# A change to a kernel

A Trainium2 kernel in raw Bass. Each change is traced through the code before it is run; then its result is given, and at the end why.

## The inputs

From the reference program:

~~~python
D_MODEL = 2048
BATCH = 1
SEQ = 256
DEPTH = 1
GRID_W = 64
CTX_LEN = 256
EPS = 1e-6
A_WIDTH = D_MODEL // 2
A_HEAD = 64
A_HEADS = A_WIDTH // A_HEAD
A_DECAY_RANK = 64
A_ICLR_RANK = 64
A_LN_EPS = 64e-5
B_WIDTH = D_MODEL // 2
B_HEADS = 4
B_KEY = B_WIDTH // 2
B_DK = B_KEY // B_HEADS
B_DV = B_WIDTH // B_HEADS
B_GATE_RANK = 16
B_GATE_NORM = 16.0
B_CHUNK = 64
IN_SIZES = (3 * A_WIDTH, A_WIDTH, 2 * A_DECAY_RANK, 2 * A_ICLR_RANK,
            B_KEY, B_KEY, B_WIDTH, B_WIDTH, 2 * B_GATE_RANK, D_MODEL, D_MODEL)
P_IN = 3 * A_WIDTH + A_WIDTH + 2 * A_DECAY_RANK + 2 * A_ICLR_RANK + 2 * B_KEY + 2 * B_WIDTH + 2 * B_GATE_RANK + 2 * D_MODEL
_first_inputs = first_inputs
_narrow_inputs = first_inputs
DEPTH_2 = 2
HEAD_DIM = 128
ROPE_THETA = 10000.0
NORM_EPS = 1e-6
A_HEADS_2 = 8
A_WIDTH_2 = A_HEADS_2 * HEAD_DIM
DIL_CONFIGS = ((128, 1), (512, 4), (2048, 16))
B_VDIM = 2 * HEAD_DIM
B_WIDTH_2 = B_HEADS * B_VDIM
Q_BLOCK = 128
C_HEADS = D_MODEL // HEAD_DIM
def setup_inputs(seed=0):
    out = dict(first_inputs(seed))
    for name, value in second_inputs(seed + 1).items():
        if name != "x":
            out[name + "_2"] = value
    return out
def setup_inputs(seed=0):
    import zlib
    import numpy as np
    out = dict(_drawn_inputs(seed))
    spreads = {}
    factors = {'norm_ab_2': 4.393, 'subln_ab_2': 8.0, 'norm_c_2': 8.0, 'final_norm_2': 2.84}
    for name, (base, spread) in spreads.items():
        noise = np.random.default_rng([zlib.crc32(name.encode()), seed]).standard_normal(out[name].shape)
        drawn = base * np.exp(spread * noise) if base else spread * noise
        out[name] = __import__('jax').numpy.asarray(drawn.astype(out[name].dtype))
    for name, factor in factors.items():
        out[name] = (out[name] * factor).astype(out[name].dtype)
    return out
~~~

## The kernel

This version passes the check below. Parts that the changes do not touch are left out, as marked.

~~~python
import itertools
import math
from contextlib import ExitStack
import concourse.bass as bass
from concourse import mybir
F32 = mybir.dt.float32
F32R = mybir.dt.float32r
ALU = mybir.AluOpType
ACT = mybir.ActivationFunctionType
AX = mybir.AxisListType
P = 128
T = 256
# ... lines 13 to 17 left out
C = 64
# ... lines 19 to 21 left out
GH = 4
# ... lines 23 to 30 left out
S_MERGE = S_GLA + U_GLA * GH
# ... lines 32 to 45 left out
for _name, _w in (("norm_g", KT), ("b_mod", 48), ("final_g", KT), ("norm_ab", KT), ("norm_c", KT),
                  ("final_norm", KT), ("b_norm_g", 2), ("subln", 2), ("gk_b", 8), ("lam", 4), ("cond", 32)):
    PV[_name] = slice(_n, _n + _w)
# ... lines 49 to 52 left out
CN = {}
_n = 0
for _name, _w in (("ident", P), ("mean", P), ("head", P), ("keep", 512), ("strict", 2 * C), ("incl", 2 * C),
                  ("one", 4 * C), ("merge", 4 * C), ("last", 2 * C), ("eye", C), ("gmask", 2 * P)):
    CN[_name] = slice(_n, _n + _w)
    _n += _w
NCN = _n
CN2 = {"cos": slice(0, 512), "sin": slice(512, 1024), "dil": slice(1024, 1024 + 384), "caus": slice(1408, 1408 + 384)}
NCN2 = 1408 + 384
def build(nc, stream, narrow, xT, par, pair_par, gk_w, consts, consts2, outT):
    ctx = ExitStack()
    with ctx:
# ... lines 65 to 81 left out
        ps = ctx.enter_context(nc.psum_tensor("ps", [P, 8, 512], F32))
# ... lines 83 to 86 left out
            def wait(self, eng, value):
                eng.wait_ge(self.sem, value + self.base)
# ... lines 89 to 136 left out
        def split_lo(pool, slot, s):
# ... lines 138 to 142 left out
            nc.gpsimd.tensor_tensor(wlo[slot], raw[slot], whi[slot].bitcast(F32), ALU.subtract).then_inc(lo_done, 1)
# ... lines 144 to 173 left out
        both = slice(0, 2)
# ... lines 175 to 190 left out
        W = work_stack.enter_context(nc.sbuf_tensor("W", [P, WORK], F32))
# ... lines 192 to 195 left out
        sq = W[:, 9728:9728 + 2048].rearrange("p (b s t) -> p b s t", b=4, s=2)
# ... lines 197 to 249 left out
        def sp_start(sp):
            for n in range(4):
                k = slice(n * KT // 4, (n + 1) * KT // 4)
# ... lines 253 to 287 left out
        def pe_norm(pe, k):
            pe.wait_ge(s_sqd if k % 2 else s_sqa, k // 2 + 1)
            j = k % 4
            nc.tensor.matmul(ps[32 * j:32 * j + 32, 7, :], meanw[:, 0:32], sq[:, j], start=k < 4, stop=k >= KT - 4)\
# ... lines 292 to 344 left out
        def dve_group_mod(dve, q):
            dve.wait_ge(s_turn, q + 1)
            bias = pv[:, PV["b_mod"]].unsqueeze(2).broadcast_to([P, 48, 2])
            rows = ps[:, 6, 0:4 * KT].rearrange("p (n c) -> p n c", c=2)
            g = pv[:, PV["norm_g"]].unsqueeze(2).broadcast_to([P, KT, 2])
            for half in range(2):
                n = slice(KT * half + GT * q, KT * half + GT * q + GT)
                nc.vector.tensor_tensor(mod_v[:, n, :], rows[:, n, :], bias[:, n, :], ALU.add).then_inc(s_mod, 1)
            dve.wait_ge(s_mod, 2 * q + 2)
            n, kk = slice(KT + GT * q, KT + GT * q + GT), slice(GT * q, GT * q + GT)
# ... lines 355 to 361 left out
        def dve_hl(dve, k):
            for s in range(2):
                dve.wait_ge(s_xn, 2 * k + s + 1)
                dve.wait_ge(s_hhi, 2 * k + s + 1)
                nc.vector.scalar_tensor_tensor(alo[:, s, k, :], xin[:, s, k, :], mod_v[:, k, s:s + 1],
                                               ahi[:, s, k, :].bitcast(F32), ALU.add, ALU.subtract).then_inc(s_hlo, 1)
# ... lines 368 to 370 left out
        def act_mod(act):
            for k in range(0, KT, 2):
# ... lines 373 to 376 left out
                nc.scalar.activation(sq[:, k % 4], xin[:, :, k, :], ACT.Square).then_inc(s_sqa, 1)
# ... lines 378 to 400 left out
        def dve_mod(dve):
            for k in range(1, KT, 2):
# ... lines 403 to 406 left out
                nc.vector.tensor_tensor(sq[:, k % 4], xin[:, :, k, :], xin[:, :, k, :], ALU.mult).then_inc(s_sqd, 1)
# ... lines 408 to 423 left out
        def pe_lora(pe, kt):
            half, k = kt // UK, kt % UK
            ends = dict(start=kt == 0, stop=False), dict(start=False, stop=kt == KT - 1)
# ... lines 427 to 430 left out
            cols = slice(NARROW * k, NARROW * k + P)
            nc.tensor.matmul(ps[:, 4, :], nhi[:, half, cols], ahi[:, :, kt, :], **ends[0])
            nc.tensor.matmul(ps[:, 4, :], nhi[:, half, cols], alo[:, :, kt, :], start=False, stop=False)
            ins = nc.tensor.matmul(ps[:, 4, :], nlo[:, half, cols], ahi[:, :, kt, :], **ends[1])
# ... lines 435 to 437 left out
            for t in range(2):
                out, slot = ps[:, 2 + t, :], 2 * half + t
                nc.tensor.matmul(out, whi[slot][:, k, :], ahi[:, :, kt, :], **ends[0])
                nc.tensor.matmul(out, whi[slot][:, k, :], alo[:, :, kt, :], start=False, stop=False)
                ins = nc.tensor.matmul(out, wlo[slot][:, k, :], ahi[:, :, kt, :], **ends[1])
# ... lines 443 to 453 left out
        def pool_narrow(pool, n):
            pool.wait_ge(nhi_done, n + 1)
            nc.gpsimd.tensor_tensor(nlo[:, n, 0:NW], nraw[n], nhi[:, n, 0:NW].bitcast(F32), ALU.subtract).then_inc(nlo_done, 1)
# ... lines 457 to 463 left out
        def area(cols):
            a = place[0]
            place[0] += cols
            assert place[0] <= WORK, place[0]
            return W[:, a:a + cols]
# ... lines 469 to 478 left out
        TA, CW = MB, YY
# ... lines 480 to 511 left out
        keep = cns[:, CN["keep"]]
        ORDER = ((4, 5, 6, 7, 0, 1, 2, 3), (7, 6, 5, 4, 3, 2, 1, 0))
        LEVELS = 5
        names = ("pst_in:16 hp:3 pad_k:2 pad_v:2 pad_r:1 conv_k:12 conv_v:12 conv_r:9 kk:1 kksq:1 "
                 "nrm_mm:1 lnn:1 rsn:1 kkn_ok:1 lora_mm:4 tw_ok:2 ta_ok:2 logw:1 cw:2 exps:2 ar_ok:4 dec_ok:3 "
                 "be1:1 be_ok:1 kd:1 kd2:1 ka_ok:1 rho_ok:1 bon1:1 bon_ok:1 zc:1 tz:1 z_ok:1 bonus_mm:1 bonp_ok:1 "
                 "prod_b:1 prod_a:1 prod_k:2 prod_q:2 ev_mb:2 ev_x1:2 ev_x:2 ev_mk:2 ev_q:2 "
                 "t_mm:10 xt_ev:10 y_mm:9 y_ev:9 x_mm:8 x_up:8 xtf_mm:1 xtf:2 "
                 "bt_mm:2 kt_mm:2 vt_mm:1 bt_ok:2 kt_ok:2 vt_ok:1 rhs_mm:8 rhs_ev:8 u_mm:8 u_ev:8 s_mm:7 st_ok:13 "
                 "kept:12 rho_mm:4 taken:7 out_mm:1 ys1:1 ys_ok:1 mean_mm:1 dev_ok:1 dsq:1 var_mm:1 lnv:1 rsv:1 y1:1 y2:1 pair_done:1 "
# ... lines 522 to 533 left out
        def side(n):
            return slice(C * n, C * n + C)
        def quarter(n, d):
            return slice(C * n + H * d, C * n + H * d + H)
        def cell(h, a, b=0):
            o = (h * 4 + a * 2 + b) * C
            return slice(o, o + C)
        def chunk(c):
            return slice(C * c, C * c + C)
        H = C // 2
        def cell_x(d, h, a, e):
            o = (((h * 2 + a) * 2 + d) * 2 + e) * C
            return slice(o, o + C)
# ... lines 547 to 608 left out
        def both_ways(q):
            for d in range(2):
                c = ORDER[d][q]
# ... lines 612 to 617 left out
        def pe_inverse(pe, i, feed):
# ... lines 619 to 687 left out
            def to_tokens(lv):
# ... lines 689 to 699 left out
                else:
                    R["ev_q"].wait(pe, i * 2 + 2)
                    R["conv_v"].wait(pe, i * 12 + 12)
                    turned(vc).then_inc(R["vt_mm"].sem, 1)
# ... lines 704 to 769 left out
        def pe_scan(pe, i, feed):
# ... lines 771 to 775 left out
            def taken_in(q):
                for d, h, tile, b, a, e, cols in both_ways(q):
                    ins = nc.tensor.matmul(ps[side(e), 2 + h, 0:C], MK[side(b), d, cell(h, a, e)], VT[side(b), tile, side(h)],
                                           start=True, stop=q == 0, skip_group_check=True)
                return ins
            fills = FILL if j < PAIRS else FILL_LAST
            R["vt_ok"].wait(pe, i + 1)
# ... lines 783 to 787 left out
            for q in range(8):
                old = ST[:, q % 2]
                if q:
                    R["taken"].wait(pe, i * 7 + q)
                    R["st_ok"].wait(pe, i * 13 + 2 * q - 1)
                    apart(pe)
                    for d, h, tile, b, a, e, cols in both_ways(q):
                        ins = nc.tensor.matmul(ps[side(e), 2 + h, 0:C], AL[side(h), d, cols], old[side(h), d],
                                               start=False, stop=True, skip_group_check=True)
# ... lines 797 to 808 left out
                if q >= 4:
                    for d, h, tile, b, a, e, cols in both_ways(q):
                        ins = nc.tensor.matmul(ps[side(h), 6 + d, cols], old[side(h), d], RHO[side(h), d, cols],
                                               start=q == 4, stop=False, skip_group_check=True)
                    ins.then_inc(R["rho_mm"].sem, 1)
                if q < 7:
                    for d, h, tile, b, a, e, cols in both_ways(q):
                        nc.tensor.matmul(ps[side(h), 4 + d, 0:C], KTK[side(b), d, tile, side(h)], VT[side(b), tile, side(h)],
                                         start=True, stop=False, skip_group_check=True)
# ... lines 818 to 823 left out
                if q < 7:
                    for d, h, tile, b, a, e, cols in both_ways(q):
                        ins = nc.tensor.matmul(ps[side(h), 4 + d, 0:C], BT[side(b), d, tile, side(h)], UU[side(b), side(h)],
                                               start=False, stop=True, skip_group_check=True)
                    ins.then_inc(R["s_mm"].sem, 1)
                    taken_in(q + 1).then_inc(R["taken"].sem, 1)
                if q >= 4:
                    R["rho_mm"].wait(pe, i * 4 + q - 3)
                    apart(pe)
                    for d, h, tile, b, a, e, cols in both_ways(q):
                        nc.tensor.matmul(ps[side(h), 6 + d, cols], VT[side(b), tile, side(h)], BKR5[side(b), h, 1, d, tile],
                                         start=False, stop=False, skip_group_check=True)
                        ins = nc.tensor.matmul(ps[side(h), 6 + d, cols], UU[side(b), side(h)], BKR5[side(b), h, 0, d, tile],
                                               start=False, stop=q == 7, skip_group_check=True)
# ... lines 838 to 929 left out
        def act_inverse(act, i):
# ... lines 931 to 942 left out
            R["z_ok"].wait(act, i)
# ... lines 944 to 982 left out
            nc.scalar.activation(zs, zt, ACT.Tanh, scale=0.5).then_inc(R["tz"].sem, 1)
            turned(5, 0)
            R["vt_mm"].wait(act, i + 1)
            nc.scalar.activation(VT, ps[:, 7, :].rearrange("p (c f) -> p c f", c=4), ACT.Copy).then_inc(R["vt_ok"].sem, 1)
            turned(5, 1)
        def act_scan(act, i):
# ... lines 989 to 995 left out
            def kept(q):
                R["st_ok"].wait(act, i * 13 + 2 * q - 1)
# ... lines 998 to 1077 left out
        def dve_lo(dve, j, n):
# ... lines 1079 to 1082 left out
            nc.vector.tensor_tensor(low, raw[s % RING], high.bitcast(F32), ALU.subtract).then_inc(lo_done, 1)
        def eight(v):
            return v.rearrange("p (c t) -> p c t", c=8)
        def bc8(mask):
            return mask.unsqueeze(1).broadcast_to([P, 8, C])
# ... lines 1088 to 1120 left out
        def dve_decay(dve, j):
# ... lines 1122 to 1125 left out
            nc.vector.tensor_tensor_scan(CW[:, 0, :], keep, TW[:, 0, :], 0.0, ALU.mult, ALU.add).then_inc(R["cw"].sem, 1)
            nc.vector.tensor_tensor_scan(CW[:, 1, ::-1], keep, TW[:, 1, ::-1], 0.0, ALU.mult, ALU.add)\
# ... lines 1128 to 1132 left out
        def dve_conv_v(dve, j):
            if j:
                R["vt_mm"].wait(dve, j)
# ... lines 1136 to 1140 left out
        def dve_key_lo(dve, j):
            R["ksh"].wait(dve, j + 1)
            nc.vector.tensor_tensor(key_lo, halves[j % 2], key_hi.bitcast(F32), ALU.subtract).then_inc(R["ksl"].sem, 1)
# ... lines 1144 to 1147 left out
        def dve_beta(dve, j):
# ... lines 1149 to 1152 left out
            nc.vector.scalar_tensor_tensor(BE, TA, 1.0, kkn.unsqueeze(1).broadcast_to([P, 2, 512]), ALU.add, ALU.mult)\
# ... lines 1154 to 1162 left out
        def dve_keyed_ways(dve, j):
            R["kd"].wait(dve, j + 1)
            nc.vector.tensor_tensor(TA, TA, kc.unsqueeze(1).broadcast_to([P, 2, 512]), ALU.mult).then_inc(R["kd2"].sem, 1)
# ... lines 1166 to 1169 left out
        def dve_alpha(dve, j):
# ... lines 1171 to 1174 left out
            for d in range(2):
                at, before = (slice(1, C), slice(0, C - 1)) if d == 0 else (slice(0, C - 1), slice(1, C))
                nc.vector.scalar_tensor_tensor(eight(AL[:, d, :])[:, :, at], eight(CW[:, d, :])[:, :, before], -1.0,
                                               k8[:, :, at], ALU.mult, ALU.mult).then_inc(R["ar_ok"].sem, 1)
                edge = slice(0, 1) if d == 0 else slice(C - 1, C)
                nc.vector.tensor_scalar(eight(AL[:, d, :])[:, :, edge], k8[:, :, edge], -1.0, None, ALU.mult)\
                    .then_inc(R["ar_ok"].sem, 1)
        def dve_rho(dve, j):
            DECS = decays[j % 2]
            R["conv_r"].wait(dve, j * 9 + 9)
            nc.vector.tensor_tensor(halves[j % 2].rearrange("p (d t) -> p d t", d=2), CW[:, :, 0:T],
                                    rc.unsqueeze(1).broadcast_to([P, 2, T]), ALU.mult).then_inc(R["rho_ok"].sem, 1)
            ends = eight(CW[:, 0, :])[:, :, C - 1]
            nc.vector.tensor_copy(DECS[:, 0:4, 0], ends[:, 4:8]).then_inc(R["dec_ok"].sem, 1)
            nc.vector.tensor_copy(DECS[:, 4:8, 0], ends[:, 0:4]).then_inc(R["dec_ok"].sem, 1)
# ... lines 1190 to 1206 left out
        def dve_gated(dve, i):
# ... lines 1208 to 1210 left out
            nc.vector.scalar_tensor_tensor(ydev, ydev, pp[:, PP["ln_g"]:PP["ln_g"] + 1], yrs, ALU.mult, ALU.mult)\
                .then_inc(R["y1"].sem, 1)
            R["y1"].wait(dve, i + 1)
# ... lines 1214 to 1217 left out
            R["z_ok"].wait(dve, i + 1)
# ... lines 1219 to 1222 left out
        def dve_inverse(dve, i, conv_v):
# ... lines 1224 to 1226 left out
            def one_head(h):
                return slice(2 * h * P, 2 * h * P + 2 * P)
            def masked(out, bank, h, mask, signal):
                nc.vector.tensor_tensor(out[:, :, one_head(h)].rearrange("p d (c t) -> p d c t", c=4),
                                        ps[:, bank, :].rearrange("p (d c t) -> p d c t", d=2, c=4),
                                        mask.unsqueeze(2).broadcast_to([P, 2, 4, C]), ALU.mult).then_inc(R[signal].sem, 1)
            def queried(h):
                R["prod_q"].wait(dve, i * 2 + h + 1)
                nc.vector.tensor_tensor(BKR[:, 512 * h:512 * h + 512].rearrange("p (d x t) -> p d x t", d=2, x=4),
                                        ps[:, 7, :].rearrange("p (d x t) -> p d x t", d=2, x=4),
                                        incl.unsqueeze(2).broadcast_to([P, 2, 4, C]), ALU.mult)\
# ... lines 1238 to 1243 left out
            if i:
                R["mh"].wait(dve, i)
                nc.vector.tensor_tensor(sum_lo, ysum, sum_hi.bitcast(F32), ALU.subtract).then_inc(R["ml"].sem, 1)
            R["prod_a"].wait(dve, i + 1)
            for h in range(2):
                nc.vector.tensor_tensor(X_heads[:, h], ps[:, 4 + h, :].rearrange("p (d a t) -> p d a t", d=2, a=2),
                                        one.unsqueeze(2).broadcast_to([P, 2, 2, P]), ALU.mult).then_inc(R["ev_x1"].sem, 1)
            R["ev_x1"].wait(dve, i * 2 + 2)
            for d in range(2):
                x = X_ways[:, d].rearrange("p c (e t) -> p c e t", e=2)
                nc.vector.tensor_tensor(x, x, eye.unsqueeze(1).unsqueeze(1).broadcast_to([P, 4, 2, C]), ALU.add)\
# ... lines 1255 to 1264 left out
            for lv in range(1, LEVELS):
                for d in range(2):
                    R["y_mm"].wait(dve, i * 9 + (lv - 1) * 2 + d + 1)
                    nc.vector.tensor_tensor(YY[:, d, 0:T].rearrange("p (b c t) -> p b c t", b=2, c=4),
                                            ps[:, 2 + 2 * d:4 + 2 * d, 0:P].rearrange("p b (c t) -> p b c t", c=4),
                                            merge[:, lv - 1, d].unsqueeze(1).unsqueeze(1).broadcast_to([P, 2, 4, H]),
                                            ALU.mult).then_inc(R["y_ev"].sem, 1)
                if lv == 1 and i:
                    R["vh"].wait(dve, i)
                    R["ysq"].wait(dve, i)
                    nc.vector.tensor_tensor(sum_lo, ytmp, sum_hi.bitcast(F32), ALU.subtract).then_inc(R["dsq"].sem, 1)
                if lv == 2 and i:
                    dve_gated(dve, i - 1)
                if lv == 3:
                    R["bh"].wait(dve, i + 1)
                    nc.vector.tensor_tensor(sum_lo, bon, sum_hi.bitcast(F32), ALU.subtract).then_inc(R["bl"].sem, 1)
# ... lines 1281 to 1295 left out
            R["tz"].wait(dve, i + 1)
            nc.vector.scalar_tensor_tensor(zs, zs, 1.0, zt, ALU.add, ALU.mult).then_inc(R["z_ok"].sem, 1)
# ... lines 1298 to 1304 left out
        def dve_scan(dve, i):
# ... lines 1306 to 1308 left out
            def state(q):
                R["s_mm"].wait(dve, i * 7 + q + 1)
                if q == 0:
                    nc.vector.tensor_tensor(ST[:, 1], ps[:, 4:6, 0:C],
                                            decays[i % 2][:, 0, :].unsqueeze(2).broadcast_to([P, 2, C]), ALU.mult)\
                        .then_inc(R["st_ok"].sem, 1)
                else:
                    R["kept"].wait(dve, i * 12 + 2 * q)
                    for d in range(2):
                        nc.vector.scalar_tensor_tensor(ST[:, (q + 1) % 2, d, :], ps[:, 4 + d, 0:C],
                                                       decays[i % 2][:, q, d:d + 1], SD[:, d, :], ALU.mult, ALU.add)\
                            .then_inc(R["st_ok"].sem, 1)
# ... lines 1321 to 1377 left out
            dve_scaled_keys(dve, 0)
            dve_bonus_in(dve, 0)
            conv_v = dve_conv_v(dve, 0)
            for i in range(PAIRS):
                dve_inverse(dve, i, conv_v)
                if i == PAIRS - 1:
                    dve_gate_weights(dve, 0)
                conv_v = dve_scan(dve, i)
        place[0] = 2048
        YB = area(KT // 2 * T).rearrange("p (k t) -> p k t", t=T)
        VF = area(1024)
        GL = area(1024).rearrange(dd, d=2)
        GE = area(1024).rearrange(dd, d=2)
        GC = area(1024).rearrange(dd, d=2)
        QD = area(512).rearrange(dd, d=2)
        KI = area(512).rearrange(dd, d=2)
        KS = area(1024).rearrange(dd, d=2)
        VTG = area(1024).rearrange("p (c f) -> p c f", c=4)
        KST = area(1024).rearrange("p (d c f) -> p d c f", d=2, c=4)
        AT = area(512).rearrange("p (d c t) -> p d c t", d=2, c=2)
        SG = area(1024).rearrange("p (b d v) -> p b d v", b=2, d=2)
        zg = area(512)
# ... lines 1400 to 1410 stand in the diff
                     (s_rstd, 1), (s_lcp, 3), (s_pads, 1), (s_masks, 16)))
        free.extend((handle, U_MOD // DEEP * 16) for handle in mraw_in)
        free.extend((handle, 16) for handle in s_x + nraw_in)
        retire(R)
        G = counts("g", names, GH)
        y16 = W[:, 0:KT * T].rearrange("p (k t) -> p k t", k=KT)
        Y_PARTS = (slice(0, 4), slice(4, 8), slice(8, 12), slice(12, 14), slice(14, 16))
        def q_held(i):
            return ps[:, 4, T:] if i else ps[:, 0, 0:T]
        def z_held(i, n):
            return ps[:, 0, T:] if i == 0 and n == 0 else ps[:, 4, T * n:T * n + T]
        def y_high(act, n):
            k = Y_PARTS[n]
            nc.scalar.activation(ahi[:, 1, k, :], y16[:, k, :], ACT.Copy).then_inc(M["yhi"].sem, 1)
        def y_low(dve, n):
            k = Y_PARTS[n]
            M["yhi"].wait(dve, n + 1)
            nc.vector.tensor_tensor(alo[:, 1, k, :], y16[:, k, :], ahi[:, 1, k, :].bitcast(F32), ALU.subtract)\
                .then_inc(M["ylo"].sem, 1)
        def pe_gates(pe, i):
            G["gw_ok"].wait(pe, 2 * i + 2)
            for d in range(2):
# ... lines 1433 to 1437 left out
                    next(feed)
            fill(4)
            R["ys1"].wait(pe, PAIRS)
            pe_gates(pe, 0)
            R["ys_ok"].wait(pe, PAIRS)
            nc.tensor.matmul(ps[:, 3, 0:T], headw, ysum, start=True, stop=True).then_inc(R["mean_mm"].sem, 1)
            fill(4)
            R["dsq"].wait(pe, PAIRS)
            nc.tensor.matmul(ps[:, 3, T:], headw, ytmp, start=True, stop=True).then_inc(R["var_mm"].sem, 1)
            for _ in feed:
                pass
            R["lnv"].wait(pe, PAIRS)
        def pe_gla(pe, feed):
            for i in range(GH):
                def tile(k, out, sel):
                    mm_tile(pe, S_GLA, i, U_GLA, k, out, sel)
                def next_v(u):
                    s = S_GLA + (i + 1) * U_GLA + u
                    mm_unit(pe, s % RING, s, ps[:, 1, :], both, UK * u, u == 0, u == 1)
                if i == 0:
                    pe_gla_first(pe, feed)
                else:
# ... lines 1460 to 1466 stand in the diff
                G["qd_ok"].wait(pe, i + 1)
                G["ki_ok"].wait(pe, i + 1)
                if i:
                    G["lns"].wait(pe, i)
                for d in range(2):
                    for c in range(2):
                        t = slice(P * c, P * c + P)
                        ins = nc.tensor.matmul(ps[:, 7, (2 * d + c) * P:(2 * d + c) * P + P], KI[:, d, t], QD[:, d, t],
                                               start=True, stop=True)
                ins.then_inc(G["att_mm"].sem, 1)
                tile(10, ps[:, 4, T:], 0)
                G["vf_ok"].wait(pe, 2 * i + 2)
                G["gl1"].wait(pe, 2 * i + 2)
                for c in range(4):
                    for m in range(2):
                        o = (c % 2) * T + m * P
                        ins = nc.tensor.transpose(ps[:, 5 + c // 2, o:o + P], VF[:, m * 512 + c * P:m * 512 + c * P + P],
                                                  ident)
                ins.then_inc(G["vt_mm"].sem, 1)
                G["ks_ok"].wait(pe, i + 1)
                for d in range(2):
                    for c in range(4):
                        ins = nc.tensor.transpose(ps[:, 2 + d, c * P:c * P + P], KS[:, d, c * P:c * P + P], ident)
                ins.then_inc(G["kst_mm"].sem, 1)
                if i + 1 < GH:
                    next_v(0)
                G["at_ok"].wait(pe, 2 * i + 2)
                G["vt_ok"].wait(pe, i + 1)
                if i:
                    G["head_done"].wait(pe, i)
                else:
                    G["z_ok"].wait(pe, 2)
                for m in range(2):
                    for d in range(2):
                        for c in range(2):
                            o = m * T + P * c
# ... lines 1503 to 1532 stand in the diff
                G["sq"].wait(pe, i + 1)
                for m in range(2):
                    ins = nc.tensor.matmul(ps[:, 7, 0:T], meanw, sqg[:, m * T:m * T + T], start=m == 0, stop=m == 1)
                ins.then_inc(G["ms_mm"].sem, 1)
        def act_gla(act):
            for i in range(GH):
                def hi(*ks):
                    for k in ks:
                        s = S_GLA + i * U_GLA + k
                        split_hi(act, s % RING, s)
                def values(n):
                    act.wait_ge(unit_used, S_GLA + i * U_GLA + (2, 10)[n])
                    if i:
                        G["vt_mm"].wait(act, i)
                    nc.scalar.activation(VF[:, 512 * n:512 * n + 512], ps[:, (1, 3)[n], :], ACT.Copy).then_inc(G["vf_ok"].sem, 1)
                if i == 0:
                    act_ysum(act, PAIRS - 1)
                values(0)
                if i:
                    hi(6, 7, 8)
                hi(9)
# ... lines 1554 to 1568 left out
                nc.scalar.activation(QD, GC[:, :, 0:T], ACT.Exp, scale=1.0 / 16).then_inc(G["eq"].sem, 1)
                nc.scalar.activation(KI, GC[:, :, 0:T], ACT.Exp, scale=-1.0 / 16).then_inc(G["ekn"].sem, 1)
                for d in range(2):
                    end = GC[:, d, (C - 1 if d == 0 else 0)::C]
# ... lines 1573 to 1578 left out
                if i == GH - 1:
# ... lines 1580 to 1582 left out
                if i == GH - 1:
                    G["head_done"].wait(act, GH - 1)
                    G["const"].wait(act, 2 + GH - 1)
# ... lines 1586 to 1588 left out
                for n in range(2):
                    nc.scalar.activation(zg[:, T * n:T * n + T], z_held(i, n), ACT.Tanh, scale=0.5).then_inc(G["tz"].sem, 1)
                if i + 1 < GH:
                    hi(15)
                G["vt_mm"].wait(act, i + 1)
                nc.scalar.activation(VTG.rearrange("p c f -> p (c f)"), ps[:, 5:7, :].rearrange("p b n -> p (b n)"),
                                     ACT.Copy).then_inc(G["vt_ok"].sem, 1)
                G["kst_mm"].wait(act, i + 1)
                nc.scalar.activation(KST.rearrange("p d c f -> p (d c f)"), ps[:, 2:4, :].rearrange("p b n -> p (b n)"),
                                     ACT.Copy).then_inc(G["kst_ok"].sem, 1)
                if i + 1 < GH:
                    hi(16)
                G["o_mm"].wait(act, i + 1)
                nc.scalar.activation(sqg, ps[:, 0, :], ACT.Square).then_inc(G["sq"].sem, 1)
                if i + 1 < GH:
                    hi(17)
                G["ms_mm"].wait(act, i + 1)
                nc.scalar.activation(rsg, ps[:, 7, 0:T], ACT.Ln, bias=kst_[:, 3:4], scale=KT * P / 256.0)\
                    .then_inc(G["lns"].sem, 1)
                G["lns"].wait(act, i + 1)
                nc.scalar.activation(rsg, rsg, ACT.Exp, scale=-0.5).then_inc(G["rs"].sem, 1)
        def pool_gla(pool):
            with pool.Fori(0, GH) as i:
                for k in range(U_GLA):
                    split_lo(pool, (S_GLA + k + LEAD) % RING, (i, U_GLA, S_GLA + k + LEAD))
        def dve_gate_weights(dve, i):
# ... lines 1615 to 1620 left out
            nc.vector.tensor_copy(gkw[0:32, :].rearrange("p (d n) -> p d n", d=2), gw4[0:32, :, P * i:P * i + P])\
                .then_inc(G["gw_ok"].sem, 1)
            nc.vector.tensor_copy(gbias[:, 0:2].unsqueeze(2), gk_b[:, :, i:i + 1]).then_inc(G["gw_ok"].sem, 1)
        def dve_gla(dve):
            nc.vector.memset(kst_[:, 3:4], EPS).then_inc(G["const"].sem, 1)
            nc.vector.tensor_scalar(small[:, 68:70], pv[:, PV["b_norm_g"]], 0.5, None, ALU.mult).then_inc(G["const"].sem, 1)
            dve_ysum(dve, PAIRS - 1)
            dve_ydev(dve, PAIRS - 1, 3)
            G["const"].wait(dve, 2)
            for i in range(GH):
                G["gw_ok"].wait(dve, 2 * i + 2)
                G["gabs"].wait(dve, 2 * i + 2)
                for d in range(2):
                    nc.vector.tensor_scalar(GL[:, d, :], ps[:, 5 + d, :], gbias[:, d:d + 1], 0.0, ALU.add, ALU.min)\
                        .then_inc(G["gl1"].sem, 1)
                G["gl1"].wait(dve, 2 * i + 2)
                G["gln"].wait(dve, i + 1)
                nc.vector.tensor_tensor(GL, GL, GE, ALU.subtract).then_inc(G["gl2"].sem, 1)
                G["gl2"].wait(dve, i + 1)
                nc.vector.tensor_tensor_scan(GC[:, 0, :], keep, GL[:, 0, :], 0.0, ALU.mult, ALU.add)\
                    .then_inc(G["gc"].sem, 1)
                nc.vector.tensor_tensor_scan(GC[:, 1, ::-1], keep, GL[:, 1, ::-1], 0.0, ALU.mult, ALU.add)\
# ... lines 1643 to 1652 stand in the diff
                G["eq"].wait(dve, i + 1)
                dve.wait_ge(unit_used, i * U_GLA + (S_GLA + 4))
                nc.vector.scalar_tensor_tensor(QD, QD, P ** -0.5, q_held(i).unsqueeze(1).broadcast_to([P, 2, T]),
                                               ALU.mult, ALU.mult).then_inc(G["qd_ok"].sem, 1)
                G["ekn"].wait(dve, i + 1)
                dve.wait_ge(unit_used, i * U_GLA + (S_GLA + 8))
                nc.vector.tensor_tensor(KI, KI, ps[:, 2, 0:T].unsqueeze(1).broadcast_to([P, 2, T]), ALU.mult)\
                    .then_inc(G["ki_ok"].sem, 1)
                G["eks"].wait(dve, i + 1)
                nc.vector.tensor_tensor(KS, KS, ps[:, 2, :].unsqueeze(1).broadcast_to([P, 2, 512]), ALU.mult)\
                    .then_inc(G["ks_ok"].sem, 1)
                if i == GH - 1:
                    y_low(dve, 0)
                    y_low(dve, 1)
                G["att_mm"].wait(dve, i + 1)
                for d in range(2):
                    nc.vector.scalar_tensor_tensor(AT[:, d], ps[:, 7, d * T:d * T + T].rearrange("p (c t) -> p c t", c=2),
                                                   3e38, gmask[:, d].unsqueeze(1).broadcast_to([P, 2, P]), ALU.min,
                                                   ALU.mult).then_inc(G["at_ok"].sem, 1)
                if i == GH - 1:
                    y_low(dve, 2)
                    y_low(dve, 3)
                G["tz"].wait(dve, 2 * i + 2)
                for n in range(2):
                    z = zg[:, T * n:T * n + T]
                    nc.vector.scalar_tensor_tensor(z, z, 1.0, z_held(i, n), ALU.add, ALU.mult).then_inc(G["z_ok"].sem, 1)
# ... lines 1679 to 1696 stand in the diff
                G["z_ok"].wait(dve, 2 * i + 2)
                for m in range(2):
                    nc.vector.tensor_tensor(sqg[:, m * T:m * T + T], ps[:, 0, m * T:m * T + T], rsg, ALU.mult)\
                        .then_inc(G["y1"].sem, 1)
                G["y1"].wait(dve, 2 * i + 2)
                for m in range(2):
                    nc.vector.scalar_tensor_tensor(YB[:, 2 * i + m, :], sqg[:, m * T:m * T + T], small[:, 68 + m:69 + m],
                                                   zg[:, m * T:m * T + T], ALU.mult, ALU.mult)\
                        .then_inc(G["head_done" if m else "const"].sem, 1)
        M = counts("m", "yhi ylo x_in c_in tg m1 m2 mix mhi mlo xr gate_in0 gate_in1 gate_acc gate_mm gate_ok", 1)
        retire(G)
        def act_ysplit(act):
            split_hi(act, (S_MERGE + LEAD) % RING, S_MERGE + LEAD)
            G["head_done"].wait(act, GH)
            G["const"].wait(act, 2 + GH)
            y_high(act, 4)
            split_hi(act, (S_MERGE + 1 + LEAD) % RING, S_MERGE + 1 + LEAD)
        def dve_ysplit(dve):
            y_low(dve, 4)
        work_stack.close()
        XR = ctx.enter_context(nc.sbuf_tensor("XR", [P, KT, T], F32))
        cns2 = sb("cns2", NCN2)
        V = ctx.enter_context(nc.sbuf_tensor("V", [P, 5648], F32))
        mix_stack = ExitStack()
        mhl = mix_stack.enter_context(nc.sbuf_tensor("mhl", [P, 2, KT, T], F32R))
        mhi, mlo = mhl[:, 0], mhl[:, 1]
        graw = [mix_stack.enter_context(nc.sbuf_tensor(f"graw{u}", [P, UK * P], F32)).ap()
                .rearrange("p (k n) -> p k n", k=UK) for u in range(2)]
        vplace = [0]
        def varea(cols):
            a = vplace[0]
            vplace[0] += cols
            assert vplace[0] <= 5648, vplace[0]
            return V[:, a:a + cols]
        tg = varea(1024).rearrange("p (b n) -> p b n", b=2)
        mx = varea(512).rearrange("p (b n) -> p b n", b=2)
# ... lines 1733 to 1739 stand in the diff
                    b = S_MERGE + U_MERGE * n
                    bank = 4 - 4 * n
                    if n:
                        G["head_done"].wait(pe, GH)
                    mm_tile(pe, b, i, 12, 0, ps[:, bank, 0:T], 0)
                    mm_tile(pe, b, i, 12, 2, ps[:, bank + 1, 0:T], 0)
                    M["gate_ok"].wait(pe, i * 2 + n)
                    for u in range(2):
                        M["ylo"].wait(pe, (2, 5)[u])
                        mm_unit(pe, (b + 4 + u) % RING, i * 12 + (b + 4 + u), ps[:, bank + 2 + u, 0:T], 1, UK * u, True,
                                True)
                    M["gate_acc"].wait(pe, (i * 2 + n + 1) * KT)
                    nc.tensor.matmul(ps[:, 6 - bank, T:T + 1], gacc, kst_[:, 2:3], start=True, stop=True)\
                        .then_inc(M["gate_mm"].sem, 1)
        def act_merge(act):
            with act.Fori(0, KT // 2) as i:
                def hi(*ks):
                    for k in ks:
                        split_hi(act, (S_MERGE + k + LEAD) % RING, (i, 12, S_MERGE + k + LEAD))
                for n in range(2):
                    k = U_MERGE * n
                    bank = 4 - 4 * n
# ... lines 1762 to 1778 left out
        def sp_merge(sp):
            with sp.Fori(0, KT // 2) as i:
                for r in range(2 * U_MERGE):
# ... lines 1782 to 1784 left out
                    if r6 in (2, 3):
                        u = r6 - 2
                        R["pair_done"].wait(sp, PAIRS)
                        G["gl1"].wait(sp, 2 * GH)
# ... lines 1789 to 1798 left out
        def dve_merge(dve):
            with dve.Fori(0, KT // 2) as i:
                for n in range(2):
# ... lines 1802 to 1825 left out
                    nc.vector.tensor_tensor(mlo[:, nsl, :].rearrange("p a t -> p (a t)"), mx[:, n, :],
                                            mhi[:, nsl, :].rearrange("p a t -> p (a t)").bitcast(F32), ALU.subtract)\
# ... lines 1828 to 1834 left out
        def out_phase(name, base, gate, hl, ready, gain, width, split, act_then):
            N = S[name] = counts(name, "done half sq hhi hlo acc accs mm a1 a2 root r tab" + (" x" if base == S_OUT3 else ""), 1)
# ... lines 1837 to 1855 left out
            def act_(act):
                def hi(i, k):
                    split_hi(act, (base + k + LEAD) % RING, (i, RING, base + k + LEAD))
                def tile(i, n):
# ... lines 1860 to 1868 left out
                    if width > T:
                        nc.scalar.activation(sqv[:, n, T:], x, ACT.Square, scale=pv[:, PV["final_g"]][:, g:g + 1])\
                            .then_inc(N["sq"].sem, 2)
                        ins.then_inc(N["sq"].sem, 1)
                    else:
                        ins.then_inc(N["sq"].sem, 3)
                    if not split:
                        N["sq"].wait(act, 3 * g + 3)
# ... lines 1877 to 1898 left out
            def dve_(dve):
                nc.vector.memset(ps[:, 7, 0:width], 0.0).then_inc(N["acc"].sem, 1)
                def pair(i, last=False):
                    for n in range(2):
# ... lines 1903 to 1916 left out
                        if split:
                            done.wait(dve, i * 2 + n + 1)
                            N["hhi"].wait(dve, i * 2 + n + 1)
                            nc.vector.scalar_tensor_tensor(alo[:, 0, gsl, :].rearrange("p a t -> p (a t)"), x, gain[:, gsl],
                                                           ahi[:, 0, gsl, :].rearrange("p a t -> p (a t)").bitcast(F32),
                                                           ALU.mult, ALU.subtract).then_inc(N["hlo"].sem, 1)
                        if last and n:
                            break
                        N["sq"].wait(dve, i * 6 + 3 * n + 3)
# ... lines 1926 to 1962 left out
        def pe_sums(pe, name, width):
# ... lines 1964 to 1966 left out
            N["sq"].wait(pe, 3 * KT)
# ... lines 1968 to 1981 left out
        def dve_tables(dve, name, part):
# ... lines 1983 to 1986 left out
            s2 = held.unsqueeze(1).broadcast_to([P, 2, T])
# ... lines 1988 to 2011 left out
        def dve_after_out1(dve):
            dve_scales(dve, "out1", 2 * T)
            dve_tables(dve, "out1", slice(T, 2 * T))
        def dve_lam(dve):
            L["lex"].wait(dve, 1)
            nc.vector.tensor_tensor(lamv[:, 4:5], lamv[:, 3:4], lamv[:, 2:3], ALU.subtract).then_inc(L["d"].sem, 1)
# ... lines 2018 to 2025 left out
        def dve_after_out2(dve):
            dve_scales(dve, "out2", T)
            dve_tables(dve, "out2", slice(0, T))
# ... lines 2029 to 2037 left out
        def dve_final(dve):
# ... lines 2039 to 2041 left out
            for k in range(4, KT, 4):
                nc.vector.tensor_tensor(XR[:, k:k + 4, :], XR[:, k:k + 4, :],
                                        ps[:, 7, 0:T].unsqueeze(1).broadcast_to([P, 4, T]), ALU.mult).then_inc(N["x"].sem, 1)
        def pool_final(pool):
# ... lines 2046 to 2048 left out
            nc.gpsimd.tensor_tensor(XR[:, 0:4, :], XR[:, 0:4, :], sr[:, T:2 * T].unsqueeze(1).broadcast_to([P, 4, T]),
# ... lines 2050 to 2052 left out
        def head_phase(name, base, heads, maskname, y0, out, ready, scale, pe_between, residual):
            A = counts(name, ("copy:4 part:4 rot:4 t2:2 t1:2 qk:2 s_mm sm mx nm p rc pn pt_mm pt_ok vf vt_mm vt_ok o_mm zs tz "
                                                 "zz y yhi done xr"), heads)
            mask = cns2[:, CN2[maskname]]
            def pe_(pe):
# ... lines 2058 to 2061 left out
                def body(i, more):
# ... lines 2063 to 2073 left out
                    ins.then_inc(A["vt_mm"].sem, 1)
# ... lines 2075 to 2080 left out
                    A["vt_ok"].wait(pe, i + 1)
                    A["pt_ok"].wait(pe, i + 1)
                    nc.tensor.matmul(ps[:, 6, 0:T], vt[:, 0, :], pt[:, 0:T], start=True, stop=False)
                    nc.tensor.matmul(ps[:, 6, P:T], vt[:, 1, :], pt[:, T:], start=False, stop=True)\
                        .then_inc(A["o_mm"].sem, 1)
# ... lines 2086 to 2095 left out
            def act_(act):
                with act.Fori(0, heads) as i:
# ... lines 2098 to 2121 left out
                    A["vt_mm"].wait(act, i + 1)
                    nc.scalar.activation(vt.rearrange("p c f -> p (c f)"), ps[:, 5, 0:T], ACT.Copy).then_inc(A["vt_ok"].sem, 1)
# ... lines 2124 to 2126 left out
                    nc.scalar.activation(ztan, zz, ACT.Tanh, scale=0.5).then_inc(A["tz"].sem, 1)
# ... lines 2128 to 2132 left out
            def dve_(dve):
                def body(i, first=False):
                    if not first:
                        A["done"].wait(dve, i)
                    for b in range(2):
                        half = slice(T * b, T * b + T)
# ... lines 2139 to 2179 left out
                    A["tz"].wait(dve, i + 1)
                    nc.vector.scalar_tensor_tensor(zz, ztan, 1.0, zz, ALU.add, ALU.mult).then_inc(A["zz"].sem, 1)
                    A["zz"].wait(dve, i + 1)
                    A["o_mm"].wait(dve, i + 1)
# ... lines 2184 to 2187 left out
                    nc.vector.tensor_tensor(alo[:, 1, nsl, :].rearrange("p a t -> p (a t)"), yv,
                                            ahi[:, 1, nsl, :].rearrange("p a t -> p (a t)").bitcast(F32), ALU.subtract)\
# ... lines 2190 to 2204 left out
        def diff_phase(name, base, heads, y0, scale):
            names = ("copy:8 part:8 rot:8 t2:4 t1:4 qk:4 s_mm:2 sm:2 mx:4 nm:4 p:4 rc:1 rl:1 pn:4 pd:2 pt_mm:1 pt_ok:1 vf:1 vt_mm:1 "
                     "vt_ok:1 o_mm:1 zs:1 tz:1 zz:1 sq:1 ms_mm:1 lns:1 rs:1 y1:1 y2:2 yhi:1 done:1")
            B = counts(name, names, heads)
            mask = cns2[:, CN2["caus"]]
            s2 = scale.unsqueeze(1).broadcast_to([P, 2, T])
            def halves2(v):
                return v.rearrange("p (m t) -> p m t", m=2)
            def pe_(pe):
                def unit(i, k, k0):
                    mm_wide(pe, (base + k) % RING, i * U_DIFF + (base + k), 0, acts[:, :, 0], k0, k0 == 0, k0 > 0)
                def body(i, more):
# ... lines 2217 to 2239 left out
                    ins.then_inc(B["vt_mm"].sem, 1)
# ... lines 2241 to 2246 left out
                    B["vt_ok"].wait(pe, i + 1)
# ... lines 2248 to 2253 left out
                    ins.then_inc(B["o_mm"].sem, 1)
                    if more:
                        unit(i, U_DIFF, 0)
                    B["sq"].wait(pe, i + 1)
                    for m in range(2):
                        ins = nc.tensor.matmul(ps[:, 5, 0:T], meanw, yv2[:, m * T:m * T + T], start=m == 0, stop=m == 1)
                    ins.then_inc(B["ms_mm"].sem, 1)
# ... lines 2261 to 2267 left out
            def act_(act):
                with act.Fori(0, heads) as i:
# ... lines 2270 to 2304 left out
                    B["vt_mm"].wait(act, i + 1)
                    nc.scalar.activation(vt2.rearrange("p c f -> p (c f)"), ps[:, 7, :], ACT.Copy)\
                        .then_inc(B["vt_ok"].sem, 1)
# ... lines 2308 to 2314 left out
                    nc.scalar.activation(zt2, zz2, ACT.Tanh, scale=0.5).then_inc(B["tz"].sem, 1)
                    B["o_mm"].wait(act, i + 1)
                    nc.scalar.activation(yv2, ps[:, 4, :], ACT.Square).then_inc(B["sq"].sem, 1)
                    hi(16)
                    B["ms_mm"].wait(act, i + 1)
                    nc.scalar.activation(rs2, ps[:, 5, 0:T], ACT.Ln, bias=kst_[:, 3:4], scale=KT * P / 256.0)\
                        .then_inc(B["lns"].sem, 1)
                    B["lns"].wait(act, i + 1)
                    nc.scalar.activation(rs2, rs2, ACT.Exp, scale=-0.5).then_inc(B["rs"].sem, 1)
# ... lines 2324 to 2328 left out
            def dve_(dve):
                with dve.Fori(0, heads) as i:
                    B["done"].wait(dve, i)
                    for n in range(4):
                        half = slice(n % 2 * T, n % 2 * T + T)
# ... lines 2334 to 2379 left out
                    B["tz"].wait(dve, i + 1)
                    nc.vector.scalar_tensor_tensor(zz2, zt2, 1.0, zz2, ALU.add, ALU.mult).then_inc(B["zz"].sem, 1)
                    B["rs"].wait(dve, i + 1)
                    nc.vector.tensor_tensor(halves2(yv2), halves2(ps[:, 4, :]),
                                            rs2.unsqueeze(1).broadcast_to([P, 2, T]), ALU.mult).then_inc(B["y1"].sem, 1)
                    B["y1"].wait(dve, i + 1)
                    B["zz"].wait(dve, i + 1)
                    for m in range(2):
                        half = slice(m * T, m * T + T)
# ... lines 2389 to 2393 left out
                    nc.vector.tensor_tensor(alo[:, 1, nsl, :].rearrange("p a t -> p (a t)"), yv2,
                                            ahi[:, 1, nsl, :].rearrange("p a t -> p (a t)").bitcast(F32), ALU.subtract)\
# ... lines 2396 to 2492 left out
def _shape_constants():
# ... lines 2494 to 2500 left out
    cn[:, CN["keep"]] = (tok % C != 0).reshape(1, -1)
# ... lines 2502 to 2534 left out
def kernel(x, c, ctx, c_ctx, w_mod, b_mod, norm_g, w_in, conv_w, a_w0, a_w2, a_a0, a_a2, a_k_k, a_k_a,
# ... lines 2536 to 2555 left out
    v_b, z_b = (units(wi[:, a:a + 1024]).reshape(GH, 2, 2, P, UK * P) for a in (5376, 6400))
# ... lines 2557 to 2602 left out
~~~

## The check

Each version is built for the chip and then run in the instruction-level simulator with its race detector on. The run must end, and the outputs must be finite and agree with the reference within bounds. A version can fail by a data race, a semaphore race, a deadlock, NaN or inf, wrong values, a read of memory that it has not written, or a refusal by the build. The simulator fills memory that was never written with NaN and refuses most reads of bytes that still belong to an earlier tile. The race detector takes semaphore waits and drains, with what follows from them, as order. Queue order serves between TensorE's matmuls and transposes, except in the row-tile case below; on another engine it does not order a compute instruction's write after an earlier compute instruction's read, whatever the distance. It also counts as data races, when nothing orders them, two engines on one PSUM bank and 32-partition quadrant, reads included; two matmuls from different row tiles of one tiling mode into one bank and quadrant; and two Pool instructions in which different Q7 cores both read or both write the same 16 partitions, the cores being counted from each operand's start partition. A wait on an engine's compute instruction covers its earlier compute instructions. Most reads of SBUF or PSUM bytes last written under another tensor's name are refused, padding included.

## Change 1, to the kernel above

~~~diff
--- before.py
+++ after.py
@@ -1400,11 +1400,12 @@
         sqg = area(512)
         rsg = area(256)
         DEC = area(16).rearrange("p (d c) -> p d c", d=2)
+        SUF = area(16).rearrange("p (d c) -> p d c", d=2)
         gkw_all, gkw, gbias = kck, pad0[:, 0:256], pad0[:, 256:260]
         gmask = cns[:, CN["gmask"]].rearrange("p (d t) -> p d t", d=2)
         names = ("gw_in=16 gw_ok:2 gk_mm:2 vf_ok:2 gabs:2 gexp:1 gln:1 gl1:2 gl2:1 gc:2 dif:2 eq:1 ekn:1 eks:1 dec:2 "
-                 "qd_ok:1 ki_ok:1 ks_ok:1 att_mm:1 at_ok:2 vt_mm:1 vt_ok:1 kst_mm:1 kst_ok:1 ds_mm:7 "
-                 "st_ok:14 o_step:3 o_mm:1 tz:2 z_ok:2 sq:1 ms_mm:1 lns:1 rs:1 y1:2 head_done:1 const=6")
+                 "qd_ok:1 ki_ok:1 ks_ok:1 att_mm:1 at_ok:2 vt_mm:1 vt_ok:1 kst_mm:1 kst_ok:1 ds_mm:4 "
+                 "suf:4 st_ok:8 o_step:3 o_mm:1 tz:2 z_ok:2 sq:1 ms_mm:1 lns:1 rs:1 y1:2 head_done:1 const=6")
         free.extend(((mod_used, U_MOD), (s_sqa, KT // 2), (s_sqd, KT // 2), (s_sqmm, KT), (s_xn, 2 * KT),
                      (s_hhi, 2 * KT), (s_hlo, 2 * KT), (s_turn, GROUPS), (s_row, GROUPS), (s_mod, 2 * GROUPS), (s_gm, GROUPS), (s_par, 16), (s_cns, 16),
                      (nhi_done, 2), (nlo_done, 2), (narrow_used, 1), (s_silu, 1), (s_cond, 3), (s_ms, 2), (s_part, 1), (s_comb, 1), (s_root, 1),
@@ -1460,7 +1461,7 @@
                     G["z_ok"].wait(pe, 2 * i)
                     tile(2, q_held(i), 0)
                     tile(4, ps[:, 4, 0:T], 0)
-                    G["st_ok"].wait(pe, 14 * i)
+                    G["st_ok"].wait(pe, 8 * i)
                     pe_gates(pe, i)
                     tile(6, ps[:, 2, :], both)
                 tile(8, ps[:, 3, :], both)
@@ -1503,30 +1504,35 @@
                             nc.tensor.matmul(ps[:, 0, o:o + P], VTG[:, c, m * P:m * P + P], AT[:, d, c],
                                              start=m == 0 and d == 0 and c == 0, stop=False, skip_group_check=True)
                 G["kst_ok"].wait(pe, i + 1)
+                def context():
+                    for d in range(2):
+                        for c in range(2, 4):
+                            ins = nc.tensor.matmul(ps[:, 5 + d, 0:T], KST[:, d, c], VTG[:, c, :], start=c == 2, stop=c == 3)
+                    ins.then_inc(G["ds_mm"].sem, 1)
                 def addition(q):
-                    if q >= 2:
-                        G["st_ok"].wait(pe, i * 14 + 2 * q - 2)
+                    if q >= 5:
+                        G["st_ok"].wait(pe, i * 8 + 2 * (q - 4))
                     for d in range(2):
                         c = ORDER[d][q]
                         tk = slice(C * (c % 2), C * (c % 2) + C)
                         ins = nc.tensor.matmul(ps[:, (2, 5)[q % 2] + d, 0:T], KST[tk, d, c // 2], VTG[tk, c // 2, :],
                                                start=True, stop=True)
                     ins.then_inc(G["ds_mm"].sem, 1)
-                addition(0)
-                for q in range(8):
+                context()
+                addition(4)
+                for q in range(4, 8):
                     if q < 6:
                         addition(q + 1)
-                    if q >= 4:
-                        G["st_ok"].wait(pe, i * 14 + 2 * q)
-                        for d in range(2):
-                            c = ORDER[d][q]
-                            for m in range(2):
-                                o = m * T + C * c
-                                ins = nc.tensor.matmul(ps[:, 0, o:o + C], SG[:, q % 2, d, m * P:m * P + P],
-                                                       QD[:, d, C * c:C * c + C], start=False, stop=q == 7 and d == 1,
-                                                       skip_group_check=True)
-                        if q < 7:
-                            ins.then_inc(G["o_step"].sem, 1)
+                    G["st_ok"].wait(pe, i * 8 + 2 * (q - 3))
+                    for d in range(2):
+                        c = ORDER[d][q]
+                        for m in range(2):
+                            o = m * T + C * c
+                            ins = nc.tensor.matmul(ps[:, 0, o:o + C], SG[:, q % 2, d, m * P:m * P + P],
+                                                   QD[:, d, C * c:C * c + C], start=False, stop=q == 7 and d == 1,
+                                                   skip_group_check=True)
+                    if q < 7:
+                        ins.then_inc(G["o_step"].sem, 1)
                 ins.then_inc(G["o_mm"].sem, 1)
                 if i + 1 < GH:
                     next_v(1)
@@ -1643,10 +1649,16 @@
                     .then_inc(G["gc"].sem, 1)
                 G["gc"].wait(dve, 2 * i + 2)
                 for d in range(2):
-                    g3 = GC[:, d, :].rearrange("p (c t) -> p c t", t=C)
-                    e = C - 1 if d == 0 else 0
+                    ends = GC[:, d, (C - 1 if d == 0 else 0)::C]
+                    nc.vector.tensor_copy(SUF[:, d, 0:4], ends[:, 0:4]).then_inc(G["suf"].sem, 1)
+                    after = slice(None, 3, -1) if d == 0 else slice(4, None)
+                    nc.vector.tensor_tensor_scan(SUF[:, d, after], keep[:, 1:5], ends[:, after], 0.0, ALU.mult, ALU.add)\
+                        .then_inc(G["suf"].sem, 1)
+                for d in range(2):
+                    G["suf"].wait(dve, 4 * i + 2 * d + 2)
                     nc.vector.tensor_tensor(KS[:, d, :].rearrange("p (c t) -> p c t", t=C),
-                                            g3[:, :, e:e + 1].broadcast_to([P, 8, C]), g3, ALU.subtract)\
+                                            SUF[:, d, :].unsqueeze(2).broadcast_to([P, 8, C]),
+                                            GC[:, d, :].rearrange("p (c t) -> p c t", t=C), ALU.subtract)\
                         .then_inc(G["dif"].sem, 1)
                 if i == 0:
                     dve_gated(dve, PAIRS - 1)
@@ -1679,18 +1691,18 @@
                 if i + 1 < GH:
                     dve_gate_weights(dve, i + 1)
                 G["dec"].wait(dve, 2 * i + 2)
-                for q in range(7):
-                    G["ds_mm"].wait(dve, i * 7 + q + 1)
+                for q in range(3, 7):
+                    G["ds_mm"].wait(dve, i * 4 + q - 2)
                     if q >= 5:
                         G["o_step"].wait(dve, i * 3 + q - 4)
                     for d in range(2):
                         c = ORDER[d][q]
                         new = SG[:, (q + 1) % 2, d, :]
                         add = ps[:, (2, 5)[q % 2] + d, 0:T]
-                        if q == 0:
+                        if q == 3:
                             nc.vector.tensor_copy(new, add).then_inc(G["st_ok"].sem, 1)
                         else:
-                            G["st_ok"].wait(dve, i * 14 + 2 * (q - 1) + d + 1)
+                            G["st_ok"].wait(dve, i * 8 + 2 * (q - 4) + d + 1)
                             nc.vector.scalar_tensor_tensor(new, SG[:, q % 2, d, :], DEC[:, d, c:c + 1], add,
                                                            ALU.mult, ALU.add).then_inc(G["st_ok"].sem, 1)
                 G["rs"].wait(dve, i + 1)
@@ -1733,7 +1745,7 @@
         assert M["mix"].base > 1
         def pe_merge(pe):
             G["z_ok"].wait(pe, 2 * GH)
-            G["st_ok"].wait(pe, GH * 14)
+            G["st_ok"].wait(pe, GH * 8)
             with pe.Fori(0, KT // 2) as i:
                 for n in range(2):
                     M["mix"].wait(pe, i * 2 + n - 1)
~~~

### Trace

**Step 1. The hunks.**
1. `SUF = area(16)` is added to `W` after `DEC`. `ds_mm` goes 7 to 4 and `st_ok` 14 to 8, and `suf:4` is new.
2. The PE wait before `pe_gates` becomes `8 * i`.
3. PE: a new `context()` writes banks 5 and 6. `addition` runs for q = 4, 5, 6, and the output loop for q = 4..7.
4. DVE: `SUF` is built by a copy and a scan per direction, and `KS` is then `SUF - GC`.
5. DVE state loop: q = 3..6, where q = 3 is a plain copy.
6. `pe_merge` waits `GH * 8`.

**Step 2. Is the algebra the same?** `ORDER[0]` is 4,5,6,7,0,1,2,3 and `ORDER[1]` is 7,6,5,4,3,2,1,0. Both visit chunks 4..7 at q = 0..3, and output is read only from q = 4. The old state after q = 3 is the sum over context tokens, each decayed to its chunk's end and then by every later chunk's whole decay. The exponent needed is therefore `end_c - GC_t` plus the ends of later chunks.
- d = 0: later means higher. `slice(None, 3, -1)` on eight entries is 7,6,5,4, so SUF[7]=e7 and SUF[4]=e7+e6+e5+e4.
- d = 1: later means lower. `slice(4, None)` gives SUF[4]=e4 and SUF[7]=e4+..+e7.

The multiplier `keep[:, 1:5]` comes from `tok % C != 0` at tokens 1..4, so it is all ones. Starting at `keep[:, 0:4]` would have zeroed only the first factor, so nothing hides there. Chunks 0..3 get their own ends by `tensor_copy`, as before. Exponents stay non-positive, because GL is a log gate.

**Step 3. Are the end positions right?** For d = 1 the scan runs over `::-1`, with `keep` zero at reversed indices 0, 64 and so on. The last token it visits in chunk c is 64c, and the slice `0::C` reads it. For d = 0, `C - 1::C` reads 63, 127 and so on. Each has eight columns. Operands are `[P,4]` fp32 in SBUF with the same start partition, and the same instruction already runs with a reversed output and input. The subtraction's operands are `[P,8,64]` on all sides.

**Step 4. DVE hazards around SUF.** Does the scan read finished GC? `G["gc"].wait(dve, 2 * i + 2)` precedes it. Per head the `suf` increments are d0 copy, d0 scan, d1 copy, d1 scan. The waits are 4i+2 and 4i+4: 2 and 4 at i = 0, 14 and 16 at i = 3. Each covers the pair it reads, and the declared 4 agrees. The copy writes columns 0:4 and the scan 4:8, so they are disjoint. Next head's rewrite of SUF must follow the KS subtraction's read. ACT makes the exponential of KS after that subtraction, and DVE waits `eks` at i + 1 before multiplying KS. The ACT line that waits for `dif` is left out but unchanged. The next GC scan must follow the new GC reads, and the two `suf` waits cover those.

**Step 5. The context matmuls.** `KST[:, d, c]` is [128 tokens, 128 keys] and `VTG[:, c, :]` is [128, 256]. Tiles c = 2, 3 are tokens 256..511, exactly chunks 4..7. The output is 256 fp32 columns, half a bank. The start flag at c = 2 and stop at c = 3 give one group in bank 5 and one in bank 6, with d = 0 closed before d = 1 opens elsewhere. Who else touches banks 5 and 6? ACT read the V transposes there, closed by `G["vt_ok"].wait(pe, i + 1)`. ACT and DVE read the gates there, closed by the `gl1` wait, and DVE read the previous head's states there, closed by `G["st_ok"].wait(pe, 8 * i)`. KST itself is closed by `kst_ok`.

**Step 6. Additions and banks.** `addition(4)` writes banks 2 and 3 with no state wait. Their previous readers include DVE for KI and KS (`ks_ok`) and ACT for VF (`vf_ok`) and KST (`kst_ok`), all waited. The previous head's state reads of 2 and 3 are covered by `G["st_ok"].wait(pe, 8 * i)`. `addition(5)` writes 5 and 6 and waits 8i+2, which is the q = 3 copy of both directions. `addition(6)` writes 2 and 3 and waits 8i+4, after the q = 4 reads. Could two row tiles meet in one bank? At q = 4 the slices are tk 0:64 for c = 0 in bank 2, and 64:128 for c = 3 in bank 3. At q = 6 they are c = 2 in bank 2 and c = 1 in bank 3, with a DVE round trip since q = 4. No meeting occurs.

**Step 7. Counts.** `ds_mm`: context 1, then additions 4, 5, 6 make 4. DVE waits 4i+q-2 = 1, 2, 3, 4 for q = 3..6. The q = 3 bank is `(2, 5)[1] + d`, i.e. 5 and 6, matching `context()`. At q = 4 it is 2 and 3, at q = 5 it is 5 and 6, and at q = 6 it is 2 and 3. `st_ok`: two per step over four steps is 8. The output waits are 8i+2, 4, 6, 8 for q = 4..7, reading SG slots 0,1,0,1, while DVE writes slots 0,1,0,1 at q = 3..6. These match. `DEC[:, d, c]` uses the chunk at q = 4, 5, 6, so the recurrence is unchanged.

**Step 8. SG reuse.** q = 5 overwrites slot 0 after `o_step` 3i+1, the PE read at q = 4. q = 6 overwrites slot 1 after 3i+2. The same-engine read of slot 0 at q = 4 is followed at q = 5 by the wait 8i+2+d+1 (3 or 4 at i = 0), which is that very instruction. Across heads, slot 0 is written at q = 3 after `ds_mm` 4i+1. PE signals that after waiting `st_ok` 8i and after its own earlier output reads, so both readers are behind. The last head ends at 32, and `pe_merge` waits 32. No wait for a removed count remains in the printed lines.

**Step 9. Space and overlays.** The areas from 2048 sum to 15120 columns with DEC, and 15136 with SUF. `WORK` is left out. Growth is 64 bytes per partition, and the assertion's outcome cannot be formed. What the pair phase kept at columns 15120:15136 is also left out. SUF's first write follows the head-0 `gc` chain.

**Step 10. Semaphore pool.** `suf` makes G 38 names instead of 37, so M's assignments shift by one. `assert M["mix"].base > 1` depends on that. Whichever end the free list is taken from, is a base of 0 or 1 reachable? R's entries are retired with per-pair counts. Some early singles such as `(s_rstd, 1)` carry 1. `mix` lies about 46 names in, which is clear of those in either direction unless leftovers intervene. The body of `counts` is left out, so a small risk of refusal or of a badly timed reuse remains.

**Step 11. Weighing.** No printed line shows a fault. The riskiest new access is `context()` writing banks 5 and 6, closed by `G["vt_ok"].wait(pe, i + 1)` before it and `addition(5)`'s wait of 8i+2 after it. Residual doubt sits in the shifted semaphores and the unseen overlay of SUF. The forecast is that the version should pass.

Verdict before the run: it passes the check (chance of passing: 82 in 100).

### Result

The version passed the check. It also gave the right result on a Trainium2 chip.

## Why change 1 passed

A near version deadlocked:

~~~text
DeadlockException: Deadlock detected!
simulate(): machine quiescent with 6 timeline(s) still parked — deadlock:
  Core 0: PE waits for DVE, DVE waits for ACT, ACT waits for PE.
  The program has branches, so an instruction said to be still to come may never run.
  Core 0: PE is stuck at I-18058 (RegisterMove, just after kernel.py:1541): mraw_in0 (Sem137) is 160 and must be >= 184. DVE I-7061 (Reciprocal, kernel.py:2176) would add 1, but comes 357 instructions after I-20954, where DVE is stuck; 1 more instruction would add to it.
[cut]
~~~

From that version to this one:

~~~diff
--- before.py
+++ after.py
@@ -1746,5 +1746,5 @@
         def pe_merge(pe):
             G["z_ok"].wait(pe, 2 * GH)
-            G["st_ok"].wait(pe, GH * 14)
+            G["st_ok"].wait(pe, GH * 8)
             with pe.Fori(0, KT // 2) as i:
                 for n in range(2):
~~~

The change cuts `st_ok` from 14 to 8 increments per head. The easiest break is a far consumer still counting the old way, and here that is the wait before the merge loop. Four state steps times two directions times `GH` = 4 heads give 32, and `G["st_ok"].wait(pe, GH * 8)` asks for exactly 32 above the base.

The near version differs only in keeping `GH * 14`, which is 56. Its message has PE stuck with the semaphore at 160 and needing 184. The gap of 24 equals 56 − 32. The semaphore is printed as `mraw_in0`, likely the handle that `st_ok` reuses, with base 128. DVE and ACT then wait round to PE. The deciding rule comes from the code and the message: a wait must not exceed what the increments before it can deliver.

Inside the head the counts also agree. `ds_mm` gives 4 and is awaited at `i * 4 + q - 2`. The output waits `i * 8 + 2 * (q - 3)` reach 8.

The values hold because `SUF` adds the ends of all later context chunks. `keep[:, 1:5]` is all ones, so the scan is a plain running sum. `context()` can therefore replace four chained states.

The trace in hindsight. The forecast was right. Step 8 decided it: four steps of two increments over four heads reach 32, the value `pe_merge` awaits. Step 7 carries the per-head counts, and step 2 the algebra.

The recount gives 37 names before and 38 after, area ends at 15120 and 15136, and `suf` waits of 14 and 16 at i = 3.

Step 4 rested on the left-out ACT wait for `dif`, step 9 on the left-out `WORK` and pair-phase overlays, and step 10 guessed at the body of `counts`. The pass settles all three for the simulator: the build accepted the space and the shifted semaphores, and no race was reported. The correct chip run is reported separately.

To carry over. When a change alters how often a semaphore is incremented per iteration, recount every wait on it, including waits in later phases that use the total over all iterations.
